# A change to a kernel

A Trainium2 kernel in raw Bass. Each change is traced through the code before it is run; then its result is given, and at the end why.

## The inputs

From the reference program:

~~~python
D_MODEL = 1024
BATCH = 1
SEQ = 512
DEPTH = 2
DEC_BATCH = 8
DEC_SEQ = 8
PAST_LEN = 512
PAGE_SIZE = 128
N_A_LAYERS = DEPTH // 2
N_B_LAYERS = DEPTH - N_A_LAYERS
HGRN_EXPAND = 128
H_A = D_MODEL // HGRN_EXPAND
DK_A = HGRN_EXPAND
DV_A = D_MODEL // H_A
CHUNK_A = 64
H_B = 16
HD_B = D_MODEL // H_B
Q_BLOCK = 128
D_FF = 4 * D_MODEL
EPS = 1e-6
SB_BIAS_INIT = -6.0
kernel_name = 'yoco_hgrn2_stickbreaking_decoder_step'
_drawn_inputs = setup_inputs
def setup_inputs(seed: int = 0) -> dict:
    key = jax.random.key(seed)
    ks = jax.random.split(key, 24)
    f32 = jnp.float32
    n_pages = PAST_LEN // PAGE_SIZE
    n_used = DEC_BATCH * n_pages
    n_pool = n_used + max(n_used // 4, 1)
    nrm = jax.random.normal
    page_table = jax.random.permutation(ks[0], n_pool)[:n_used].reshape(DEC_BATCH, n_pages).astype(jnp.int32)
    return {
        'x_prompt': nrm(ks[1], (BATCH, SEQ, D_MODEL), f32),
        'x_sample': nrm(ks[2], (DEC_BATCH, DEC_SEQ, D_MODEL), f32),
        'state_hgrn': 0.5 * nrm(ks[3], (N_A_LAYERS, DEC_BATCH, H_A, DK_A, DV_A), f32),
        'cache_k': nrm(ks[4], (n_pool, PAGE_SIZE, H_B, HD_B), f32),
        'cache_v': nrm(ks[5], (n_pool, PAGE_SIZE, H_B, HD_B), f32),
        'page_table': page_table,
        'lb_logits': 0.5 * nrm(ks[6], (N_A_LAYERS + 1, D_MODEL), f32),
        'w_in_a': nrm(ks[7], (N_A_LAYERS, D_MODEL, 4 * D_MODEL), f32) * D_MODEL ** -0.5,
        'g_onorm_a': 1.0 + 0.02 * nrm(ks[8], (N_A_LAYERS, D_MODEL), f32),
        'w_out_a': nrm(ks[9], (N_A_LAYERS, D_MODEL, D_MODEL), f32) * D_MODEL ** -0.5,
        'w_kv': nrm(ks[10], (D_MODEL, 2 * D_MODEL), f32) * D_MODEL ** -0.5,
        'g_kv': 1.0 + 0.02 * nrm(ks[11], (D_MODEL,), f32),
        'w_q_b': nrm(ks[12], (N_B_LAYERS, D_MODEL, D_MODEL), f32) * D_MODEL ** -0.5,
        'w_out_b': nrm(ks[13], (N_B_LAYERS, D_MODEL, D_MODEL), f32) * D_MODEL ** -0.5,
        'sb_bias': SB_BIAS_INIT + 0.1 * nrm(ks[19], (N_B_LAYERS, H_B), f32),
        'w_up': nrm(ks[14], (DEPTH, D_MODEL, D_FF), f32) * D_MODEL ** -0.5,
        'w_down': nrm(ks[15], (DEPTH, D_FF, D_MODEL), f32) * D_FF ** -0.5,
        'g_mix': 1.0 + 0.02 * nrm(ks[16], (DEPTH, D_MODEL), f32),
        'g_mlp': 1.0 + 0.02 * nrm(ks[17], (DEPTH, D_MODEL), f32),
        'g_final': 1.0 + 0.02 * nrm(ks[18], (D_MODEL,), f32),
    }
def setup_inputs(seed=0):
    import zlib
    import numpy as np
    out = dict(_drawn_inputs(seed))
    spreads = {}
    factors = {'g_onorm_a': 15.601,
     'g_kv': 21.85,
     'sb_bias': 64.0,
     'g_final': 24.414,
     'g_mlp': 4.853,
     'w_q_b': 8.0,
     'w_out_b': 8.0}
    for name, (base, spread) in spreads.items():
        noise = np.random.default_rng([zlib.crc32(name.encode()), seed]).standard_normal(out[name].shape)
        drawn = base * np.exp(spread * noise) if base else spread * noise
        out[name] = __import__('jax').numpy.asarray(drawn.astype(out[name].dtype))
    for name, factor in factors.items():
        out[name] = (out[name] * factor).astype(out[name].dtype)
    return out
~~~

## The kernel

This version passes the check below. Parts that the changes do not touch are left out, as marked.

~~~python
from contextlib import ExitStack
import concourse.bass as bass
from concourse import mybir
from concourse.alu_op_type import AluOpType as ALU
ACT = mybir.ActivationFunctionType
F32 = mybir.dt.float32
F32R = mybir.dt.float32r
U32 = mybir.dt.uint32
I32 = mybir.dt.int32
P = 128
DM = 1024
NB = DM // P
SEQ = 512
NSEQ = 8
NEW = 8
SMP = NSEQ * NEW
T = SEQ + SMP
HALF = T // 2
CH = 128
NCH = SEQ // CH
H_B = 16
# ... lines 22 to 30 left out
LEVELS = [1, 2, 4, 8, 16, 32, 64]
N_LV = len(LEVELS)
SMP_LEVELS = 3
BK = 32
NQ = P // BK
SMALL = [m for m in LEVELS if m < BK]
N_SM = len(SMALL)
LB0, LB1, GON, GKV, GMIX0, GMIX1, GMLP0, GMLP1, GFIN = range(0, 72, 8)
class Count:
    def __init__(self, sem, base=0, i=0, per=0):
        self.sem, self.base, self.i, self.per, self.k = sem, base, i, per, 0
# ... lines 42 to 49 left out
def yoco_step(nc, x_prompt, x_sample, state_hgrn, cache_k, cache_v, page_table, lb_logits, w_in_a,
# ... lines 51 to 53 left out
    with ctx:
# ... lines 55 to 86 left out
        row_head = sb("row_head", [P, H_B])
# ... lines 88 to 92 left out
        rstd = sb("rstd", [P, T])
        hT = sb("hT", [P, NB, T])
        wraw0, whi0, wlo0 = sb("wraw0", [P, 8, 256]), sb("whi0", [P, 8, 256], F32R), sb("wlo0", [P, 8, 256], F32R)
# ... lines 96 to 102 left out
        xb_hi = sb("xb_hi", [P, NB, T], F32R)
        xb_lo = sb("xb_lo", [P, NB, T], F32R)
# ... lines 105 to 124 left out
        GCOL, GW = [0, 384, 768], [384, 384, 512]
# ... lines 126 to 129 left out
        (kf, vf, khi, klo, qhi, qlo, kr, vr, uh0, ul0, ul1, Am0, tl0, tl1, tl2, tl3) = arena(
            ar, [("kf", [P, T], F32), ("vf", [P, T], F32), ("khi", [P, SEQ], F32R), ("klo", [P, SEQ], F32R),
# ... lines 132 to 145 left out
        nrm, *mlp_t = arena(ar1, [("nrm", [P, NB, T], F32)] + [(f"mlp{i}", [P, T], F32) for i in range(4)])
        relu_t, sqr_t = mlp_t[:2], mlp_t[2:]
        def ps(name, shape):
            return ctx.enter_context(nc.psum_tensor(name, shape, F32))
        acc = [ps(f"acc{s}", [P, 2, 512]) for s in range(2)]
# ... lines 151 to 156 stand in the diff
        raw_landed = [sem(f"raw_landed{s}") for s in range(2)]
        hi_done = sem("hi_done")
        lo_done = sem("lo_done")
        unit_done = sem("unit_done")
        acc_free = [sem(f"acc_free{a}") for a in range(2)]
        x_ready = sem("x_ready")
        vec_landed = sem("vec_landed")
# ... lines 164 to 170 stand in the diff
        pool_chain = sem("pool_chain")
        dve_const = sem("dve_const")
        act_const = sem("act_const")
# ... lines 174 to 177 left out
        xT_read = sem("xT_read")
# ... lines 179 to 210 left out
        U_Q = U_MLP0 + 2 * FCH * NB
        U_OB = U_Q + NB
        U_MLP1 = U_OB + NB
        U_END = U_MLP1 + 2 * FCH * NB
        X_F, X_N0, X_HG, X_N1 = 0, 2 * NB, 3 * NB, 4 * NB
# ... lines 216 to 233 left out
        def accv(a):
            return acc[a][:, :, 0:HALF]
        def t2v(t):
            return t[:].rearrange(tok2, a=2)
# ... lines 238 to 241 left out
        def _(sp):
            def panel(s, Pn, halves, first=False):
                if not first:
                    sp.wait_ge(lo_done, Pn - 1)
                for dst, src in halves:
                    sp.dma_start(dst, src).then_inc(raw_landed[s], 16)
            def plain(s, w, col):
                return [(wraw[s][:, 4 * q:4 * q + 4, :], w(q)[:, :, bass.ds(col, 256)]) for q in range(2)]
            def w_in_halves(s, h):
                parts = [(1, 0), (2, 3)][s]
                return [(wraw[s][:, :, n * P:(n + 1) * P], w_in_v[:, :, part, bass.ts(h, P)])
                        for n, part in enumerate(parts)]
            def square(Pb, w):
                with sp.Fori(0, 2) as i:
                    for s in range(2):
                        panel(s, Pb + 2 * i + s, plain(s, w, 512 * i + 256 * s))
# ... lines 258 to 268 stand in the diff
                for s in range(2):
                    panel(s, 2 * h + s, w_in_halves(s, h))
            square(U_OUT // 2, lambda q: w_out_v[:, 4 * q:4 * q + 4, :])
# ... lines 272 to 284 left out
            def kv_weights(j, a):
                wait(sp, kv_lo, 2 * j + a - 1)
                sp.dma_start(wraw0[:, :, a * P:(a + 1) * P], w_kv_v[:, :, a, bass.ds(j * P, P)]).then_inc(kv_raw[a], 16)
# ... lines 288 to 322 left out
            sp.wait_ge(lo_done, U_OB // 2 - 1)
# ... lines 324 to 327 left out
            sp.wait_ge(lo_done, U_OB // 2)
# ... lines 329 to 332 left out
            sp.wait_ge(unit_done, U_OB)
# ... lines 334 to 360 left out
        def _(pool):
            chain = Count(pool_chain)
            def link(ins):
                pool.wait_ge(pool_chain, chain.inc(ins))
            link(pool.memset(ident[:], 0.0))
            link(pool.affine_select(out=ident[:], in_=ident[:], compare_op=ALU.not_equal, fill=1.0, base=0,
                                    pattern=[[-1, P]], channel_multiplier=1))
            pool.memset(ones[:], 1.0).then_inc(pool_const, 1)
            link(pool.memset(wide[:], 0.0))
            for n, m in enumerate(SMALL):
                link(pool.memset(wide[:, n, :].rearrange("p (b j) -> p b j", j=2 * m)[:, :, m:2 * m], 1.0))
            def level_mask(n, m):
                nb = P // (2 * m)
                v = wide[:, n, :].rearrange("p (b j) -> p b j", j=2 * m)
                link(pool.affine_select(out=v, in_=v, compare_op=ALU.is_ge, fill=0.0, base=0,
# ... lines 376 to 393 stand in the diff
                    ins = pool.tensor_tensor(wlo[s][:, k:k + 2, :], wraw[s][:, k:k + 2, :],
# ... lines 395 to 402 stand in the diff
                link(pool.tensor_copy(masks[rows, N_SM, :], ident[rows, rows]))
            for n in range(2):
                rows = slice(BK * n, BK * n + BK)
                v = seqmask[rows]
                link(pool.memset(v, 1.0))
                link(pool.affine_select(out=v, in_=v, compare_op=ALU.is_ge, fill=0.0, base=0,
# ... lines 409 to 414 stand in the diff
                                        pattern=[[-w, n]], channel_multiplier=1))
                link(pool.affine_select(out=t[:], in_=t[:], compare_op=ALU.is_ge, fill=0.0, base=w - 1,
                                        pattern=[[w, n]], channel_multiplier=-1))
            link(pool.memset(tri_f[:], 1.0))
            link(pool.affine_select(out=tri_f[:], in_=tri_f[:], compare_op=ALU.is_ge, fill=0.0, base=0,
                                    pattern=[[-1, P]], channel_multiplier=1))
            link(pool.memset(neg_f[:], 0.0))
            link(pool.affine_select(out=neg_f[:], in_=neg_f[:], compare_op=ALU.is_ge, fill=NEG, base=-1,
                                    pattern=[[1, P]], channel_multiplier=-1))
            link(pool.memset(neg_s[:], 0.0))
            link(pool.affine_select(out=neg_s[:], in_=neg_s[:], compare_op=ALU.is_ge, fill=NEG, base=-1,
                                    pattern=[[1, SMP]], channel_multiplier=-1))
            v = neg_s[:].rearrange("p (s n) -> p s n", n=NEW)
            pool.affine_select(out=v, in_=v, compare_op=ALU.is_ge, fill=NEG, base=0,
                               pattern=[[-NEW, NSEQ], [0, NEW]], channel_multiplier=1).then_inc(pool_const, 1)
            def split_low(P0, P1):
# ... lines 431 to 437 stand in the diff
                    pool.wait_ge(kv_hi, 2 * j + a + 1)
                    for k in range(0, 8, 4):
                        ins = pool.tensor_tensor(wlo0[:, k:k + 4, cols], wraw0[:, k:k + 4, cols],
                                                 whi0[:, k:k + 4, cols].bitcast(F32), ALU.subtract)
                    ins.then_inc(kv_lo, 1)
            split_low(U_OB // 2, U_END // 2)
        @block.scalar
        def _(act):
            act.preload_act_table_set("natural_log_exp_and_others")
            def wsplit(s, Pn, n_use, first=False):
                act.wait_ge(raw_landed[s], 32 * n_use)
                if not first:
                    act.wait_ge(unit_done, 2 * Pn - 2)
                act.activation(whi[s][:], wraw[s][:], ACT.Copy).then_inc(hi_done, 1)
# ... lines 452 to 458 left out
            def x_squares(c):
                w = P if c < NCH else SMP
                rows = x_rows[:, c, :] if c < NCH else xs_rows[:]
                act.wait_ge(x_landed[c], 16)
                act.activation(x_sq[0:w, c, :], rows, ACT.Square, accum_out=x_ss[0:w, c:c + 1]).then_inc(x_ss_done, 1)
            act.wait_ge(dve_const, 1)
            def first_weights(q):
                ks = slice(4 * q, 4 * q + 4)
# ... lines 467 to 492 stand in the diff
            def squares(ready, m0=0, m1=NB):
                for m in range(m0, m1):
                    ready(m)
                    act.activation(nrm[:, m, :], hT[:, m, :], ACT.Square).then_inc(n_sq, 1)
            def norm_rstd(call):
                act.wait_ge(n_sum, call + 1)
                act.activation(rstd[:].rearrange(tok2, a=2), pL[:, :, 0:HALF], ACT.Ln, scale=1.0 / DM,
                               bias=eps_t[:, 0:1]).then_inc(n_rs, 1)
                act.wait_ge(n_rs, 2 * call + 1)
                act.activation(rstd[:], rstd[:], ACT.Exp, scale=-0.5).then_inc(n_rs, 1)
            def scaled_blocks(ready, call, app, g, dst, m0, m1):
                for m in range(m0, m1):
                    ready(m)
                    act.activation(dst[:, m, :], hT[:, m, :], ACT.Copy, scale=gT[:, g + m:g + m + 1]).then_inc(n_hi, 1)
                    act.activation(nrm[:, m, :], hT[:, m, :], ACT.Square).then_inc(n_sq, 1)
            def h_block(U):
                return lambda m: act.wait_ge(acc_free[m % 2], (U + m) // 2 + 2)
# ... lines 510 to 521 left out
            def log_chain(src, dst, c, want):
                act.wait_ge(*want)
                act.wait_ge(c.sem, c.inc(act.activation(dst[:], src[:], ACT.Exp, scale=-1.0)))
                act.wait_ge(c.sem, c.inc(act.activation(dst[:], dst[:], ACT.Ln, bias=1.0)))
# ... lines 526 to 542 left out
            def values(h):
                act.wait_ge(unit_done, 4 * h + 3)
                act.activation(t2v(vT), accv(0), ACT.Copy).then_inc(acc_free[0], 1)
# ... lines 546 to 575 left out
            def out_squares(p):
# ... lines 577 to 579 left out
                act.activation(oh[:, SEQ:T], pM[:, 0:SMP], ACT.Square).then_inc(o_sq, 1)
            def out_rstd(q):
# ... lines 582 to 589 left out
                act.activation(rstd[:], rstd[:], ACT.Exp, scale=-0.5).then_inc(o_rs, 1)
            def out_hi(q):
                act.wait_ge(o_out, q + 1)
                act.activation(xb_hi[:, bass.ds(q, 1), :].rearrange("p a t -> p (a t)"), oh[:], ACT.Copy).then_inc(ho_hi, 1)
# ... lines 594 to 597 left out
            def head(h, par, products, finish):
# ... lines 599 to 609 left out
                if par is not None:
                    gate_f(h)
                    wsplit(0, 2 * h + 2, h + 2)
# ... lines 613 to 622 left out
            def xa_blocks(m0, m1):
                for m in range(m0, m1):
# ... lines 625 to 628 left out
            wsplit(0, 2, 2)
            gate_q(0)
            xa_blocks(2, NB)
# ... lines 632 to 638 stand in the diff
                head(2 * i, 0, True, True)
                head(2 * i + 1, 1, True, True)
            head(NB, None, True, True)
# ... lines 642 to 644 left out
            def mlp(Ub, Hb, Xh):
                def hidden(c):
                    with act.Fori(0, 2) as i:
                        for s in range(2):
                            for a in range(2):
                                n = Hb + NB * c + 4 * i + 2 * s + a
                                act.wait_ge(acc_free[a], Ub // 2 + 8 * c + 2 * i + s + 2)
                                act.wait_ge(x_ready, Xh + NB * c + 4 * i + 2 * s + a - 1)
                                act.activation(sqr_t[a][:], relu_t[a][:], ACT.Square).then_inc(sqr_done, 1)
                                act.wait_ge(sqr_done, n + 3)
                                act.activation(xb_hi[:, bass.ds(4 * i + 2 * s + a, 1), :].rearrange("p a t -> p (a t)"),
                                               sqr_t[a][:], ACT.Copy).then_inc(hid_hi, 1)
                            wsplit(s, Ub // 2 + 8 * c + 2 * i + s + 2, Ub // 4 + 4 * c + i + 2)
# ... lines 658 to 665 left out
            def kv_blocks(m0, m1):
                for m in range(m0, m1):
                    act.wait_ge(unit_done, U_Q)
                    act.activation(xb_hi[:, m, :], hT[:, m, :], ACT.Copy, scale=gT[:, GKV + m:GKV + m + 1]).then_inc(n_hi, 1)
# ... lines 670 to 673 left out
            def soft3(src, dst, n, sm):
                act.activation(dst, src, ACT.Abs).then_inc(sm, 1)
                act.wait_ge(sm, n + 1)
                act.activation(dst, dst, ACT.Exp, scale=-1.0).then_inc(sm, 1)
                act.wait_ge(sm, n + 2)
                act.activation(dst, dst, ACT.Ln, bias=1.0).then_inc(sm, 1)
            def kv_split(j, a):
                cols = slice(a * P, (a + 1) * P)
                act.wait_ge(kv_raw[a], 16 * j + 16)
                wait(act, kv_done, 2 * j + a - 1)
                act.activation(whi0[:, :, cols], wraw0[:, :, cols], ACT.Copy).then_inc(kv_hi, 1)
# ... lines 685 to 777 left out
            act.wait_ge(unit_done, U_OB - 2)
# ... lines 779 to 792 left out
            for m in range(NB):
                act.wait_ge(AV_free, m + 1)
                act.activation(xb_hi[:, m, 0:SEQ], attn_o[:, m, 0:SEQ], ACT.Copy).then_inc(ao_hi, 1)
            act.wait_ge(kv_stored, 64 * NPAIR)
            act.wait_ge(os_sum, 2)
            act.activation(xb_hi[:, :, SEQ:T], attn_o[:, :, SEQ:T], ACT.Copy).then_inc(ao_hi, 1)
# ... lines 799 to 815 left out
        def _(dve):
            def lo_part(dst, hi, full, sem_hi, count):
                dve.wait_ge(sem_hi, count)
                dve.tensor_tensor(dst, full, hi.bitcast(F32), ALU.subtract).then_inc(x_ready, 1)
            for n in range(2):
                dve.memset(start_mark[0:1, n:n + 1], 0.0).then_inc(sqr_done, 1)
            dve.memset(eps_t[:], EPS).then_inc(acc_free[0], 1)
            dve.memset(x_ss[:], 1.0).then_inc(dve_const, 1)
            dve.memset(Amat[:], 0.0).then_inc(acc_free[1], 1)
# ... lines 825 to 827 left out
            dve.tensor_copy(hT[:, :, SEQ:T], pM[:].rearrange("p (m t) -> p m t", t=SMP)).then_inc(xT_read, 1)
            def x_block(c, b):
                bank = (pL, acc[1])[c % 2]
# ... lines 831 to 862 stand in the diff
            dve.tensor_tensor(small[:, 2 * NB:3 * NB], gT[:, LB0:LB0 + NB], gT[:, LB1:LB1 + NB], ALU.max).then_inc(lbs, 1)
            dve.wait_ge(lbs, 1)
            dve.tensor_tensor(small[:, 0:NB], gT[:, LB0:LB0 + NB], small[:, 2 * NB:3 * NB], ALU.subtract).then_inc(lbs, 1)
            dve.tensor_tensor(small[:, NB:2 * NB], gT[:, LB1:LB1 + NB], small[:, 2 * NB:3 * NB], ALU.subtract).then_inc(lbs, 1)
            def lower_bounds():
# ... lines 868 to 872 left out
                dve.tensor_tensor(small[:, 2 * NB:3 * NB], small[:, 2 * NB:3 * NB], small[:, NB:2 * NB], ALU.mult).then_inc(lbs, 1)
                dve.tensor_tensor(omlb[:], small[:, 3 * NB:4 * NB], small[:, NB:2 * NB], ALU.mult).then_inc(lbs, 1)
                dve.wait_ge(lbs, 6)
                dve.tensor_scalar(lb[:], small[:, 2 * NB:3 * NB], 2.0 ** -60, None, ALU.max).then_inc(lbs, 1)
            def add_square(call, m):
                dve.wait_ge(n_sq, NB * call + m + 1)
                if m > 1:
                    dve.wait_ge(n_tot, (NB - 1) * call + m - 1)
# ... lines 881 to 887 stand in the diff
            def first_values():
                dve.wait_ge(unit_done, 3)
                dve.tensor_tensor(t2v(vT), accv(0), t2v(rstd), ALU.mult).then_inc(acc_free[0], 1)
            def forget_in(h):
                dve.wait_ge(unit_done, 4 * h + 1)
                dve.tensor_scalar(t2v(clf), accv(0), CLAMP, None, ALU.max).then_inc(acc_free[0], 1)
            def forget_mid(h):
                dve.wait_ge(fz_act, 4 * h + 2)
                dve.wait_ge(acc_free[0], 2 * h + 2)
                dve.tensor_tensor(t2[:], clf[:], t1[:], ALU.add).then_inc(fz_dve, 1)
                dve.wait_ge(fz_act, 4 * h + 3)
                dve.tensor_scalar(Fg[:], Fg[:], omlb[:, bass.ds(h, 1)], lb[:, bass.ds(h, 1)], ALU.mult, ALU.add
                                  ).then_inc(fz_dve, 1)
            def forget_keys(h, par):
                dve.wait_ge(fz_act, 4 * h + 4)
                dve.tensor_scalar(K[par][:], t2[:], omlb[:, bass.ds(h, 1)], None, ALU.mult).then_inc(fz_dve, 1)
            def query_in(h):
                dve.wait_ge(unit_done, 4 * h + 2)
                dve.tensor_scalar(t2v(qq), accv(1), CLAMP, None, ALU.max).then_inc(acc_free[1], 1)
            def query_out(h, par):
                dve.wait_ge(q_act, 3 * h + 3)
                dve.wait_ge(acc_free[1], 2 * h + 2)
                dve.tensor_tensor(qq[:], qq[:], tq[:], ALU.mult).then_inc(q_dve, 1)
                dve.wait_ge(q_dve, 2 * h + 1)
                dve.wait_ge(fz_dve, 3 * h + 2)
                dve.tensor_tensor(Q[par][:], qq[:], Fg[:], ALU.mult).then_inc(q_dve, 1)
            def gate_in(p):
                dve.wait_ge(unit_done, 4 * p + 4)
                dve.tensor_scalar(t2v(clo), accv(1), CLAMP, None, ALU.max).then_inc(acc_free[1], 1)
            def gate_out(p):
                dve.wait_ge(og_act, 3 * p + 3)
                dve.wait_ge(acc_free[1], 2 * p + 3)
                dve.scalar_tensor_tensor(out=sgg[:], in0=clo[:], scalar=gT[:, bass.ds(GON + p, 1)], in1=to[:],
                                         op0=ALU.mult, op1=ALU.mult).then_inc(og_dve, 1)
# ... lines 922 to 931 left out
            def fold(p, pp, n):
# ... lines 933 to 944 left out
                dve.tensor_tensor(Kv, Kv, before[:, :, 1:2].to_broadcast([P, nb, m]), ALU.mult).then_inc(lev_up, 1)
                dve.tensor_tensor(Qv, Qv, before[:, :, 0:1].to_broadcast([P, nb, m]), ALU.mult).then_inc(lev_up, 1)
                dve.tensor_tensor(tot[n][:, 0:nb].rearrange("p (b j) -> p b j", j=1), before[:, :, 0:1], before[:, :, 1:2],
                                  ALU.mult).then_inc(lev_up, 1)
            def sample_decay(p, stored):
# ... lines 950 to 953 left out
                dve.tensor_tensor(Sn[:], St0[:], TOT_S.rearrange("p (s a) -> p s a", a=1).to_broadcast([P, NSEQ, P]),
                                  ALU.mult).then_inc(sn_scaled, 1)
# ... lines 956 to 960 left out
            def states(p):
                dve.wait_ge(lev_up, 21 * p + 21)
                dve.wait_ge(L_full, 14 * p + 11)
                for n in range(NCH):
# ... lines 965 to 969 left out
                    ins = dve.scalar_tensor_tensor(out=S[:, n, :], in0=S[:, n - 1, :], scalar=tot[-1][:, n:n + 1], in1=kv,
                                                   op0=ALU.mult, op1=ALU.add)
                    ins.then_inc(s_chain if n < NCH - 1 else L_free[0], 1)
# ... lines 973 to 978 left out
            def out_norm(q):
                dve.wait_ge(o_rs, 2 * q + 2)
                dve.tensor_tensor(oh[:, 0:SEQ], pO[:], rstd[:, 0:SEQ], ALU.mult).then_inc(o_norm, 1)
                dve.tensor_tensor(oh[:, SEQ:T], pM[:, 0:SMP], rstd[:, SEQ:T], ALU.mult).then_inc(M_free, 1)
# ... lines 983 to 985 left out
                dve.tensor_tensor(oh[:], oh[:], sgg[:], ALU.mult).then_inc(o_out, 1)
# ... lines 987 to 1032 left out
                    sample_values(p)
                    states(p)
                    sample_states(p)
            def xa_scaled(m):
                if m >= 4:
                    dve.wait_ge(n_hi, NB * n_app["mix0"] + m - 3)
                dve.scalar_tensor_tensor(out=xn[m % 4][:], in0=hT[:, m, :], scalar=gT[:, GMIX0 + m:GMIX0 + m + 1],
                                         in1=rstd[:], op0=ALU.mult, op1=ALU.mult).then_inc(n_xf, 1)
            def xa_low(m):
                dve.wait_ge(n_xf, m + 1)
                lo_part(xa_lo[:, m, :], xa_hi[:, m, :], xn[m % 4][:], n_hi, NB * n_app["mix0"] + m + 1)
            dve.wait_ge(rs0_full, 1)
            dve.tensor_copy(rstd[:, 0:SEQ], pL[:, 0, :]).then_inc(rs0_read, 1)
            dve.tensor_copy(rstd[:, SEQ:T], pL[:, 1, 0:SMP]).then_inc(rs0_read, 1)
# ... lines 1047 to 1049 left out
            xa_scaled(0)
            dve.wait_ge(lbs, 8)
            forget_mid(0)
            xa_scaled(1)
            xa_low(0)
            forget_keys(0, 0)
# ... lines 1056 to 1071 stand in the diff
                head(2 * i, 0, True, True)
                head(2 * i + 1, 1, True, True)
            head(NB, None, True, True)
            out_norm(NB - 1)
            out_lo(NB - 1)
            def add_to_h(Ub):
                with dve.Fori(0, 4) as i:
                    for a in range(2):
                        hv = hT[:, bass.ds(2 * i + a, 1), :].rearrange("p o (a b) -> p (o a) b", a=2)
                        dve.wait_ge(unit_done, Ub + 2 * i + a + 1)
                        dve.tensor_tensor(hv, hv, accv(a), ALU.add).then_inc(acc_free[a], 1)
            def add_to_h_last(Ub, call, app=None, g=None):
                for m in range(NB):
                    hv = hT[:, m, :].rearrange(tok2, a=2)
                    dve.wait_ge(unit_done, Ub + m + 1)
                    dve.tensor_tensor(hv, hv, accv(m % 2), ALU.add).then_inc(acc_free[m % 2], 1)
# ... lines 1088 to 1095 left out
            def mlp(Ub, Hb, call, hid_hi_t, hid_lo_t, next_norm, next_app=None, next_g=None):
                def hidden(c):
                    with dve.Fori(0, 4) as i:
                        for a in range(2):
# ... lines 1100 to 1103 left out
                            dve.scalar_tensor_tensor(out=t2v(relu_t[a]), in0=accv(a), scalar=0.0, in1=t2v(rstd), op0=ALU.max,
                                                     op1=ALU.mult).then_inc(acc_free[a], 1)
# ... lines 1106 to 1118 left out
            for m in range(NB):
                dve.wait_ge(unit_done, U_Q + m + 1)
                dve.tensor_tensor(qT[:, m, :].rearrange(tok2, a=2), accv(m % 2), t2v(rstd), ALU.mult).then_inc(acc_free[m % 2], 1)
                if m < 4:
                    scaled_low(n_app["kv"], GKV, 4 + m, xb_hi, xb_lo)
            dve.wait_ge(unit_done, U_OB)
            dve.memset(QB[:], 0.0).then_inc(qb_zero, 1)
            dve.memset(qnew[:], 0.0).then_inc(qb_zero, 1)
            dve.tensor_tensor(bias_m[:], bias_h[:], row_head[:], ALU.mult).then_inc(row_chain, 1)
# ... lines 1128 to 1145 left out
            def kv_copy(j, a):
# ... lines 1147 to 1151 left out
                dve.tensor_tensor(t2v((kf, vf)[a]), accv(0), t2v(rstd), ALU.mult).then_inc(kv_free, 1)
            def k_low(j):
                dve.wait_ge(k_hi, j + 1)
                dve.wait_ge(kv_free, 2 * j + 1)
                dve.tensor_tensor(klo[:], kf[:, 0:SEQ], khi[:].bitcast(F32), ALU.subtract).then_inc(kq_lo, 1)
# ... lines 1157 to 1172 left out
            def new_logits(j):
# ... lines 1174 to 1179 left out
                for hh in range(2):
                    ins = dve.tensor_scalar(zbN[:, hh, :], zbN[:, hh, :], bias_h[0:SMP, bass.ds(2 * j + hh, 1)], None, ALU.add)
# ... lines 1182 to 1191 left out
            def new_out(j):
                dve.wait_ge(n_pe, 2 * j + 2)
                for hh in range(2):
                    rows = slice(64 * hh, 64 * hh + 64)
                    ins = dve.tensor_copy(newO[rows, bass.ds(j, 1), :].rearrange("p a t -> p (a t)"),
# ... lines 1197 to 1211 left out
            def u_low(j, n):
                g, hh = divmod(n, 2)
                cols = slice(GCOL[g], GCOL[g] + GW[g])
# ... lines 1215 to 1336 left out
            dve.tensor_tensor(pastO[:], pastO[:], newE[:], ALU.mult).then_inc(os_sum, 1)
            dve.wait_ge(os_sum, 1)
            dve.wait_ge(n_dve, 6 * NPAIR)
            dve.tensor_tensor(attn_o[:, :, SEQ:T], pastO[:], newO[:], ALU.add).then_inc(os_sum, 1)
            for m in range(NB):
                dve.wait_ge(ao_hi, m + 1)
                dve.tensor_tensor(xb_lo[:, m, 0:SEQ], attn_o[:, m, 0:SEQ], xb_hi[:, m, 0:SEQ].bitcast(F32), ALU.subtract
                                  ).then_inc(x_ready, 1)
# ... lines 1345 to 1351 left out
            for m in range(NB):
                dve.scalar_tensor_tensor(out=nrm[:, m, :], in0=hT[:, m, :], scalar=gT[:, GFIN + m:GFIN + m + 1],
                                         in1=rstd[:], op0=ALU.mult, op1=ALU.mult).then_inc(n_xf, 1)
# ... lines 1355 to 1362 left out
        def _(pe):
            def unit(s, a, Pn, x_hi, x_lo, Xb):
                unit_part(s, a, Pn, x_hi, x_lo, Xb, 0, 8)
            def unit_part(s, a, Pn, x_hi, x_lo, Xb, k0, k1):
                if k0 == 0:
                    pe.wait_ge(acc_free[a], Pn + 1)
                for k in range(k0, k1):
                    pe.wait_ge(x_ready, Xb + k + 1)
                    for n, (w, x) in enumerate(((whi, x_hi), (whi, x_lo), (wlo, x_hi))):
                        for hf in range(2):
                            last = pe.matmul(acc[a][:, hf, 0:HALF], w[s][:, k, a * P:(a + 1) * P],
                                             x[:, k, hf * HALF:(hf + 1) * HALF], start=(k == 0 and n == 0),
                                             stop=(k == 7 and n == 2))
                if k1 == 8:
                    last.then_inc(unit_done, 1)
            def panel(s, Pn, x_hi, x_lo, Xb):
                pe.wait_ge(lo_done, Pn + 1)
                for a in range(2):
                    unit(s, a, Pn, x_hi, x_lo, Xb)
# ... lines 1382 to 1385 left out
            pe.wait_ge(pool_const, 1)
# ... lines 1387 to 1390 left out
            def x_transposed(c):
                bank = (pL, acc[1])[c % 2]
                pe.wait_ge(x_landed[c], 16)
                for b in range(2):
                    if c > 1:
                        pe.wait_ge(xT_read, 2 * (c - 2) + b + 2)
                    for m in range(4):
# ... lines 1398 to 1422 stand in the diff
                pe.wait_ge(n_tot, (NB - 1) * (call + 1))
                for hf in range(2):
                    last = pe.matmul(pL[:, hf, 0:HALF], ones[:], nrm[:, 0, hf * HALF:(hf + 1) * HALF],
# ... lines 1426 to 1432 left out
            def values_T(p):
                bank_free(0, p)
                pe.wait_ge(acc_free[0], 2 * p + 3)
# ... lines 1436 to 1464 left out
            def keys_T(p, pp):
# ... lines 1466 to 1473 left out
                pe.transpose(pM[0:SMP, P:2 * P], K[pp][:, SEQ:T], ident[:]).then_inc(M_full, 1)
# ... lines 1475 to 1506 left out
            def out_sums(p):
# ... lines 1508 to 1511 left out
                pe.matmul(pM[:, SMP:2 * SMP], ones[:], oh[:, SEQ:T], start=True, stop=True).then_inc(M_full, 1)
# ... lines 1513 to 1529 left out
            def projections(h):
                def fill(n0, n1):
                    for n in range(n0, n1):
                        (s, a), k = divmod(n // 8, 2), n % 8
                        if (a, k) == (0, 0):
# ... lines 1535 to 1543 stand in the diff
                for c in range(NCH):
# ... lines 1545 to 1554 stand in the diff
                head_products(2 * i, 0, projections(2 * i + 1), HEAD_AT)
            OUT_ORDER = [(a, k) for a in range(2) for k in range(NB - 2)] + [(0, NB - 2), (1, NB - 2)]
            def out_fill(n0, n1):
                for n in range(n0, n1):
                    a, k = OUT_ORDER[n]
                    if n == 0:
                        pe.wait_ge(lo_done, U_OUT // 2 + 1)
                    unit_part(0, a, U_OUT // 2, xb_hi, xb_lo, X_HG, k, k + 1)
            head_products(NB - 1, 1, out_fill, [0, 2, 3, 4, 5, 6, 7, 8, 9, 10, 11, 12, 13, 13, 14])
            for a in range(2):
                unit_part(0, a, U_OUT // 2, xb_hi, xb_lo, X_HG, NB - 1, NB)
            panel(1, U_OUT // 2 + 1, xb_hi, xb_lo, X_HG)
            for s in range(2):
                panel(s, U_OUT // 2 + 2 + s, xb_hi, xb_lo, X_HG)
            def panel_and_norm(Pn, x_hi, x_lo, Xb, call):
                pe.wait_ge(lo_done, Pn + 1)
                unit(0, 0, Pn, x_hi, x_lo, Xb)
                norm_sum(call)
                unit(0, 1, Pn, x_hi, x_lo, Xb)
# ... lines 1574 to 1593 left out
            def kv_fill(j, k0, k1):
                for n in range(k0, k1):
# ... lines 1596 to 1599 left out
                    pe.wait_ge(x_ready, X_KV + k + 1)
# ... lines 1601 to 1807 left out
~~~

## The check

Each version is built for the chip and then run in the instruction-level simulator with its race detector on. The run must end, and the outputs must be finite and agree with the reference within bounds. A version can fail by a data race, a semaphore race, a deadlock, NaN or inf, wrong values, a read of memory that it has not written, or a refusal by the build. The simulator fills memory that was never written with NaN and refuses most reads of bytes that still belong to an earlier tile.

## Change 1, to the kernel above

~~~diff
--- before.py
+++ after.py
@@ -151,6 +151,7 @@
         pL = ps("pL", [P, 2, 512])
         pM = ps("pM", [P, 512])
         pO = ps("pO", [P, 512])
+        F_COLS = [(0, 2 * P), (2 * P, T)]
         TB, ZB = acc[1][:, 0, :], acc[1][:, 1, :]
         def sem(name):
             return ctx.enter_context(nc.semaphore(name))
@@ -164,7 +165,7 @@
         bias_landed = sem("bias_landed")
         x_landed = [sem(f"x_landed{c}") for c in range(NCH + 1)]
         f_landed = [sem(f"f_landed{q}") for q in range(2)]
-        first_hi, first_lo = sem("first_hi"), sem("first_lo")
+        first_hi, first_lo, first_q = sem("first_hi"), sem("first_lo"), sem("first_q")
         x_ss_done, x_rs_done, diag_done, rs0_full, rs0_read, clamped = (sem(n) for n in (
             "x_ss_done", "x_rs_done", "diag_done", "rs0_full", "rs0_read", "clamped"))
         pool_const = sem("pool_const")
@@ -258,11 +259,12 @@
             def x_chunk(c):
                 sp.dma_start(x_rows[:, c, :], x_prompt[0, c * P:(c + 1) * P, :]).then_inc(x_landed[c], 16)
             sp.dma_start(xs_rows[:], x_sample.rearrange("s n d -> (s n) d")).then_inc(x_landed[NCH], 16)
-            for c in range(NCH - 1):
+            for c in range(2):
                 x_chunk(c)
             for q in range(2):
                 sp.dma_start(wraw0[:, 4 * q:4 * q + 4, 0:P], w_in_v[:, 4 * q:4 * q + 4, 1, 0:P]).then_inc(f_landed[q], 16)
-            x_chunk(NCH - 1)
+            for c in range(2, NCH):
+                x_chunk(c)
             panel(0, 0, [(wraw0[:, 4 * q:4 * q + 4, P:2 * P], w_in_v[:, 4 * q:4 * q + 4, 0, 0:P]) for q in range(2)], first=True)
             panel(1, 1, w_in_halves(1, 0), first=True)
             with sp.Fori(1, NB) as h:
@@ -376,18 +378,10 @@
                                         pattern=[[-2 * m, nb], [0, 2 * m]], channel_multiplier=1))
                 link(pool.affine_select(out=v, in_=v, compare_op=ALU.is_ge, fill=0.0, base=m - 1,
                                         pattern=[[2 * m, nb], [0, 2 * m]], channel_multiplier=-1))
-            level_mask(0, SMALL[0])
-            for k in range(0, 8, 2):
-                pool.wait_ge(first_hi, k // 4 + 1)
-                pool.tensor_tensor(wlo0[:, k:k + 2, 0:P], wraw0[:, k:k + 2, 0:P], whi0[:, k:k + 2, 0:P].bitcast(F32),
-                                   ALU.subtract).then_inc(first_lo, 1)
+            for n, m in enumerate(SMALL):
+                level_mask(n, m)
             pool.wait_ge(raw_landed[0], 32)
-            link(pool.tensor_copy(whi0[:, :, P:2 * P], wraw0[:, :, P:2 * P]))
-            for k in range(0, 8, 2):
-                ins = pool.tensor_tensor(wlo0[:, k:k + 2, P:2 * P], wraw0[:, k:k + 2, P:2 * P],
-                                         whi0[:, k:k + 2, P:2 * P].bitcast(F32), ALU.subtract)
-            ins.then_inc(lo_done, 1)
-            level_mask(1, SMALL[1])
+            pool.tensor_copy(whi0[:, :, P:2 * P], wraw0[:, :, P:2 * P]).then_inc(first_q, 1)
             def split_low_panel(s, Pn):
                 pool.wait_ge(hi_done, Pn)
                 for k in range(0, 8, 2):
@@ -395,8 +389,6 @@
                                              whi[s][:, k:k + 2, :].bitcast(F32), ALU.subtract)
                 ins.then_inc(lo_done, 1)
             split_low_panel(1, 1)
-            for n in range(2, N_SM):
-                level_mask(n, SMALL[n])
             for i in range(NQ):
                 rows = slice(BK * i, BK * i + BK)
                 link(pool.tensor_copy(masks[rows, 0:N_SM, :], wide[rows, :, rows]))
@@ -409,6 +401,10 @@
                                         pattern=[[-NEW, NSEQ // 2]], channel_multiplier=1))
                 link(pool.affine_select(out=v, in_=v, compare_op=ALU.is_ge, fill=0.0, base=NEW - 1,
                                         pattern=[[NEW, NSEQ // 2]], channel_multiplier=-1))
+            ready = pool.memset(row_head[:], 1.0)
+            ready.then_inc(pool_const, 1)
+            pool.wait_ge(pool_const, 2)
+            split_low_panel(0, 2)
             for t, w, n in ((row_head, NEW, H_B), (row_pair, 2 * NEW, NPAIR)):
                 link(pool.memset(t[:], 1.0))
                 link(pool.affine_select(out=t[:], in_=t[:], compare_op=ALU.is_ge, fill=0.0, base=0,
@@ -431,7 +427,8 @@
                 with pool.Fori(P0 // 2, P1 // 2) as i:
                     for s in range(2):
                         split_low_panel(s, 2 * i + s)
-            split_low(2, U_OB // 2)
+            split_low_panel(1, 3)
+            split_low(4, U_OB // 2)
             with pool.Fori(0, NPAIR) as j:
                 for a in range(2):
                     cols = slice(a * P, (a + 1) * P)
@@ -467,26 +464,27 @@
                 act.wait_ge(f_landed[q], 16)
                 act.activation(whi0[:, ks, 0:P], wraw0[:, ks, 0:P], ACT.Copy).then_inc(first_hi, 1)
             def first_high(hf, m0, m1):
-                cols = slice(hf * HALF, (hf + 1) * HALF)
+                cols = slice(*F_COLS[hf])
                 for m in range(m0, m1):
-                    act.wait_ge(xT_read, 2 * NCH - 2 + 2 * hf + m // 4)
+                    act.wait_ge(xT_read, 4 + 4 * hf + m // 4)
                     act.activation(xb_hi[:, m, cols], hT[:, m, cols], ACT.Copy, scale=gT[:, GMIX0 + m:GMIX0 + m + 1]
                                    ).then_inc(n_hi, 1)
             x_squares(NCH)
-            for c in range(NCH - 1):
+            for c in range(2):
                 x_squares(c)
             first_weights(0)
             act.wait_ge(dve_const, 2)
             first_high(0, 0, 2)
             first_weights(1)
             first_high(0, 2, NB)
-            x_squares(NCH - 1)
             first_high(1, 0, NB)
+            wsplit(1, 1, 1, first=True)
+            for c in range(2, NCH):
+                x_squares(c)
             act.wait_ge(x_ss_done, NCH + 1)
             act.activation(x_rs[:], x_ss[:], ACT.Ln, scale=1.0 / DM, bias=eps_t[:, 0:1]).then_inc(x_rs_done, 1)
             act.wait_ge(x_rs_done, 1)
             act.activation(x_rs[:], x_rs[:], ACT.Exp, scale=-0.5).then_inc(x_rs_done, 1)
-            wsplit(1, 1, 1, first=True)
             act.wait_ge(lbs, 3)
             act.activation(small[:, 2 * NB:4 * NB], small[:, 0:2 * NB], ACT.Exp).then_inc(lbs_act, 1)
             act.dma_start(St0[:], state_hgrn[0, :, 0].rearrange("s k v -> k s v")).then_inc(s0_landed, 16)
@@ -632,7 +630,7 @@
             act.activation(ones_r[:], ones[:], ACT.Copy).then_inc(act_const, 1)
             act.activation(ident_r[:], ident[:], ACT.Copy).then_inc(act_const, 1)
             head(1, 1, True, False)
-            act.wait_ge(pool_const, 2)
+            act.wait_ge(pool_const, 3)
             act.activation(tri_r[:], tri_f[:], ACT.Copy).then_inc(tri_done, 1)
             act.activation(neg_r[:], neg_f[:], ACT.Copy).then_inc(tri_done, 1)
             with act.Fori(1, NB // 2) as i:
@@ -831,32 +829,45 @@
                 dve.wait_ge(xT_full, 2 * c + b + 2)
                 dve.tensor_copy(hT[:, 4 * b:4 * b + 4, c * P:(c + 1) * P], bank[:, b, :].rearrange("p (m t) -> p m t", t=P)
                                 ).then_inc(xT_read, 1)
-            for c in range(2):
-                for b in range(2):
-                    x_block(c, b)
+            for b in range(2):
+                x_block(0, b)
             dve.wait_ge(vec_T, 1)
             dve.tensor_copy(gT[:], pO[:, 0:72]).then_inc(dve_const, 1)
             dve.tensor_copy(bias_h[:], pO[:, 72:72 + H_B]).then_inc(dve_const, 1)
             for b in range(2):
-                x_block(2, b)
+                x_block(1, b)
             def scaled_low(app, g, m, hi, lo):
                 dve.wait_ge(n_hi, NB * app + m + 1)
                 dve.scalar_tensor_tensor(out=lo[:, m, :], in0=hT[:, m, :], scalar=gT[:, g + m:g + m + 1],
                                          in1=hi[:, m, :].bitcast(F32), op0=ALU.mult, op1=ALU.subtract).then_inc(x_ready, 1)
-            def first_low(hf):
-                cols = slice(hf * HALF, (hf + 1) * HALF)
-                for m in range(NB):
+            def first_low(hf, m0, m1):
+                cols = slice(*F_COLS[hf])
+                for m in range(m0, m1):
                     dve.wait_ge(n_hi, NB * hf + m + 1)
                     dve.scalar_tensor_tensor(out=xb_lo[:, m, cols], in0=hT[:, m, cols], scalar=gT[:, GMIX0 + m:GMIX0 + m + 1],
                                              in1=xb_hi[:, m, cols].bitcast(F32), op0=ALU.mult, op1=ALU.subtract
                                              ).then_inc(x_ready, 1)
+            def first_weights_low(q):
+                ks = slice(4 * q, 4 * q + 4)
+                dve.wait_ge(first_hi, q + 1)
+                dve.tensor_tensor(wlo0[:, ks, 0:P], wraw0[:, ks, 0:P], whi0[:, ks, 0:P].bitcast(F32), ALU.subtract
+                                  ).then_inc(first_lo, 1)
+            first_weights_low(0)
             dve.wait_ge(dve_const, 2)
-            dve.wait_ge(xT_read, 2 * NCH - 1)
-            first_low(0)
+            dve.wait_ge(xT_read, 5)
+            first_low(0, 0, 2)
+            first_weights_low(1)
+            first_low(0, 2, 4)
             for b in range(2):
-                x_block(NCH - 1, b)
+                x_block(2, b)
+            first_low(0, 4, NB)
+            for b in range(2):
+                x_block(3, b)
             dve.wait_ge(xT_read, 2 * NCH + 1)
-            first_low(1)
+            first_low(1, 0, NB)
+            dve.wait_ge(first_q, 1)
+            dve.tensor_tensor(wlo0[:, :, P:2 * P], wraw0[:, :, P:2 * P], whi0[:, :, P:2 * P].bitcast(F32), ALU.subtract
+                              ).then_inc(lo_done, 1)
             dve.wait_ge(x_rs_done, 2)
             for c in range(NCH + 1):
                 dve.tensor_scalar(diag[:, c, :], ident[:], x_rs[:, c:c + 1], None, ALU.mult).then_inc(diag_done, 1)
@@ -881,7 +892,12 @@
                 dve.tensor_tensor(nrm[:, 0, :], nrm[:, 0, :], nrm[:, m, :], ALU.add).then_inc(n_tot, 1)
             def first_gate(dst, a, n, unit):
                 dve.wait_ge(unit_done, unit)
-                dve.tensor_tensor(t2v(dst), accv(a), t2v(rstd), ALU.mult).then_inc(acc_free[a], 1)
+                if unit == 1:
+                    for hf, (c0, c1) in enumerate(F_COLS):
+                        last = dve.tensor_tensor(dst[:, c0:c1], acc[a][:, hf, 0:c1 - c0], rstd[:, c0:c1], ALU.mult)
+                    last.then_inc(acc_free[a], 1)
+                else:
+                    dve.tensor_tensor(t2v(dst), accv(a), t2v(rstd), ALU.mult).then_inc(acc_free[a], 1)
                 dve.wait_ge(acc_free[a], (unit - 1) // 2 + 2)
                 dve.tensor_scalar(dst[:], dst[:], CLAMP, None, ALU.max).then_inc(clamped, 1)
                 dve.wait_ge(clamped, n)
@@ -1056,16 +1072,18 @@
             xa_low(1)
             xa_scaled(2)
             first_gate(qq, 1, 2, 2)
-            xa_scaled(3)
+            for m in range(3, 6):
+                xa_scaled(m)
             xa_low(2)
             query_out(0, 0)
             xa_low(3)
             first_values()
-            for m in range(4, NB):
-                xa_scaled(m)
-                if m > 4:
-                    xa_low(m - 1)
-            xa_low(NB - 1)
+            xa_low(4)
+            xa_scaled(6)
+            xa_low(5)
+            xa_scaled(7)
+            xa_low(6)
+            xa_low(7)
             dve.wait_ge(pool_const, 2)
             head(1, 1, True, False)
             with dve.Fori(1, NB // 2) as i:
@@ -1398,25 +1416,27 @@
                         last = pe.transpose(bank[:, b, m * P:(m + 1) * P], x_rows[:, c, (4 * b + m) * P:(4 * b + m + 1) * P],
                                             ident[:])
                     last.then_inc(xT_full, 1)
-            for c in range(2):
-                x_transposed(c)
+            x_transposed(0)
             pe.wait_ge(vec_landed, 96)
             pe.transpose(pO[:, 0:72], vec_rows[:], ident[0:72, 0:72])
             pe.wait_ge(bias_landed, 16)
             pe.matmul(pO[:, 72:72 + H_B], ones[0:1, :], bias_row[:], start=True, stop=True).then_inc(vec_T, 1)
-            x_transposed(2)
+            x_transposed(1)
             def first_half(hf, k0, k1):
+                c0, c1 = F_COLS[hf]
                 for k in range(k0, k1):
                     pe.wait_ge(x_ready, NB * hf + k + 1)
-                    pe.wait_ge(first_lo, k // 2 + 1)
+                    pe.wait_ge(first_lo, k // 4 + 1)
                     for n, (w, x) in enumerate(((whi0, xb_hi), (whi0, xb_lo), (wlo0, xb_hi))):
-                        last = pe.matmul(acc[0][:, hf, 0:HALF], w[:, k, 0:P], x[:, k, hf * HALF:(hf + 1) * HALF],
-                                         start=(k == 0 and n == 0), stop=(k == 7 and n == 2))
+                        last = pe.matmul(acc[0][:, hf, 0:c1 - c0], w[:, k, 0:P], x[:, k, c0:c1], start=(k == 0 and n == 0),
+                                         stop=(k == 7 and n == 2))
                 if (hf, k1) == (1, 8):
                     last.then_inc(unit_done, 1)
             pe.wait_ge(acc_free[0], 1)
-            first_half(0, 0, 4)
-            x_transposed(NCH - 1)
+            first_half(0, 0, 2)
+            x_transposed(2)
+            first_half(0, 2, 4)
+            x_transposed(3)
             first_half(0, 4, 8)
             first_half(1, 0, 8)
             def norm_sum(call):
@@ -1535,9 +1555,6 @@
                             pe.wait_ge(lo_done, 2 * h + s + 1)
                         unit_part(s, a, 2 * h + s, xa_hi, xa_lo, X_N0, k, k + 1)
                 return fill
-            def first_unit(s, a, ready, need):
-                pe.wait_ge(ready, need)
-                unit(s, a, s, xb_hi, xb_lo, X_F + NB)
             def first_rstd():
                 pe.wait_ge(diag_done, NCH + 1)
                 pe.wait_ge(xT_read, 2 * NCH + 1)
@@ -1545,10 +1562,13 @@
                     pe.matmul(pL[:, 0, c * P:(c + 1) * P], ones[:], diag[:, c, :], start=True, stop=True)
                 pe.matmul(pL[:, 1, 0:SMP], ones[0:SMP, :], diag[0:SMP, NCH, 0:SMP], start=True, stop=True).then_inc(rs0_full, 1)
             HEAD_AT = [0, 3, 5, 8, 11, 14, 16, 19, 21, 24, 26, 27, 28, 30, 32]
+            pe.wait_ge(lo_done, 1)
+            unit_part(0, 1, 0, xb_hi, xb_lo, X_F + NB, 0, 4)
             first_rstd()
-            first_unit(0, 1, lo_done, 1)
+            unit_part(0, 1, 0, xb_hi, xb_lo, X_F + NB, 4, 8)
+            pe.wait_ge(lo_done, 2)
             for a in range(2):
-                first_unit(1, a, lo_done, 2)
+                unit(1, a, 1, xb_hi, xb_lo, X_F + NB)
             head_products(0, 0, projections(1), HEAD_AT)
             with pe.Fori(1, NB // 2) as i:
                 head_products(2 * i - 1, 1, projections(2 * i), HEAD_AT)
~~~

### Trace

1. The diff in order.
- `F_COLS` splits the 576 columns as (0,256) and (256,576); widths 256 and 320.
- New semaphore `first_q`.
- SP: two x chunks, then the first weights, then chunks 2 and 3.
- Pool: all five level masks first. The splits of `wlo0[..0:P]` and `wlo0[..P:2P]` leave Pool; the `whi0[..P:2P]` copy now increments `first_q`. `split_low_panel(0, 2)` and `(1, 3)` are pulled out of the loop, and `pool_const` gains an extra increment.
- ACT: `first_high` thresholds; `wsplit(1, 1, 1)` moved up; later squares; `pool_const` 3.
- DVE: block order, `first_weights_low`, the `lo_done` increment, `first_gate`, and the order of `xa_scaled`/`xa_low`.
- PE: transposes interleaved, `first_half` by `F_COLS`, and `unit_part(0, 1, 0, ...)` around `first_rstd`.

2. `xT_read` thresholds. The sample copy gives 1, block (0,0) 2, (0,1) 3, (1,0) 4, (1,1) 5, (2,0) 6, (2,1) 7, (3,0) 8, (3,1) 9. `act.wait_ge(xT_read, 4 + 4 * hf + m // 4)` asks 4 and 5 for half 0, which needs chunks 0 and 1 only (256 columns). It asks 8 and 9 for half 1. DVE's own reads follow `dve.wait_ge(xT_read, 5)` and `2 * NCH + 1` = 9. The column split agrees with the counts.

3. Does the interleaving deadlock? PE `first_half(0, 0, 2)` needs `x_ready` 2 and `first_lo` 1. DVE gives `first_lo` 1 after `first_hi` 1, and `x_ready` 2 after `n_hi` 2. ACT issues `first_weights(0)` and `first_high(0, 0, 2)` after `xT_read` 4, which chunk 1 supplies. PE `x_transposed(2)` waits `xT_read` 2 and 3, already given. `first_half(0, 2, 4)` needs `x_ready` 4 and `first_lo` 3//4+1 = 1. DVE reaches this after `first_hi` 2. `x_transposed(3)` waits 4 and 5. DVE then does block 2, lows 4..7 (`n_hi` 8) and block 3; PE's `first_half(0, 4, 8)` asks `first_lo` 2 and `x_ready` 8. Half 1 ends with `x_ready` 16. No cycle appears.

4. PSUM: `acc[0][:, hf, 0:c1 - c0]` takes at most 320 fp32, 1280 of the bank's 2048 bytes. `first_gate` with `unit == 1` reads 256 and 320 columns from the same places. Its increment rides on the second operation; the Trainium skill's ScalarE/VectorE page on PSUM states that the VectorE queue is strict FIFO. The panel 1 unit's wait `acc_free[0]` ≥ 2 follows that increment.

5. The new DVE `tensor_tensor` on `wlo0`: SBUF operands all on partitions 0..127, F32R output as in the existing `xb_lo` writes. `whi0[..P:2P]` is written by Pool's copy, and DVE waits `first_q` 1. The raw bytes are ordered through Pool's `raw_landed[0]` wait. The operands are legal and the sources are ready.

6. Who increments `lo_done`? The old code had Pool alone: panel 0's subtraction with `ins.then_inc(lo_done, 1)`, then `split_low_panel(1, 1)`, so value 1 meant panel 0 and value 2 both. Now panel 0's increment is on DVE: `dve.tensor_tensor(wlo0[:, :, P:2 * P], ...).then_inc(lo_done, 1)`. Panel 1's stays on Pool in `split_low_panel(1, 1)`. Are the two ordered?

7. Pool's path to its increment: `first_q` is incremented by Pool's own copy, not awaited by it. Then `pool.wait_ge(hi_done, 1)`, from ACT's `wsplit(1, 1, 1, first=True)`. That ACT instruction follows `first_high(1, 0, NB)` and `raw_landed[1]` ≥ 32. `first_high` waits `xT_read` 9, which DVE gives before `first_low(1, 0, NB)`. Nothing on this path waits for DVE's `lo_done` instruction.

8. The DVE path: `first_low(1, 0, NB)` waits `n_hi` 16, then `first_q` 1, then the subtraction. `first_q` comes before Pool's panel 1 work, so DVE does not wait for that either. The two increments are concurrent: either may take `lo_done` from 0 to 1.

9. Which waits take value 1? PE has `pe.wait_ge(lo_done, 1)` before `unit_part(0, 1, 0, xb_hi, xb_lo, X_F + NB, 0, 4)`, which reads `wlo0[:, k, P:2P]`. If Pool's increment is first, PE reads bytes that DVE may still be writing. SP's `panel(0, 2, ...)` waits `lo_done` ≥ 2 - 1 = 1 before a DMA over `wraw0`, which DVE's subtraction may still be reading. Both waits can be met by the wrong increment. PE's `x_ready` waits reach 16 only, which is before the subtraction, so they do not close it.

10. Timing by size: DVE subtracts 1024 elements per partition; Pool must follow a 2048-element ACT copy and then four 512-element subtractions. DVE will usually arrive first, so values may come out right. That is a likelihood, not an order. No semaphore establishes it.

11. `acc[1]` is written by `unit_part(0, 1, 0, ...)` before `first_rstd`'s `xT_read` 9 wait. Its own wait is `acc_free[1]` ≥ 1, met by the `Amat` memset. Is chunk 3's read of `acc[1]` finished? `x_ready` 9 and later come from `first_low(1)`, after DVE's `xT_read` 9 wait; half 1's matmuls already needed it. This one is closed without `lo_done`.

12. Remaining places. `pool_const` goes 1 (`ones`), 2 (`ready`, after the chained mask links), 3 (end); DVE's 2 covers the masks and ACT's 3 covers `tri_f`. `split_low_panel(0, 2)` needs `hi_done` 2 from `wsplit(0, 2, 2)`, which precedes ACT's `pool_const` 3 wait, so there is no cycle. `row_head` is read by DVE after `unit_done` U_OB, which depends on later Pool panels. Reuse of `xn`: `xa_scaled(4)` and `(5)` follow `xa_low(0)` and `(1)`; `(6)` follows `xa_low(2)` and `(7)` `xa_low(3)`, and each waits `n_hi` for ACT's read. Parts of ACT's `xa_blocks` are left out.

13. Weighing: the column split, slots and thresholds hold. The fault is `lo_done`, raised by DVE and Pool with no order, while PE and SP wait for value 1 meaning panel 0. It is present on every schedule as an ambiguous wait; the overlaps on `wlo0` and `wraw0` follow only on some schedules. The forecast is a semaphore race on `lo_done`, with a data race as the second possibility.

Verdict before the run: it fails with a semaphore race (chance of passing: 5 in 100).

### Result

The version failed with a semaphore race.

~~~text
SemaphoreRace: SP (I-11890) waits for semaphore $103 lo_done >= 1, which can be met by DVE (I-3309) (incremented it to 1) and also by Pool (I-1273) (incremented it to 2): on hardware the wait may pass after either.
~~~

## Trying a fix

Steps 6 to 9 found it: DVE's I-3309 and Pool's I-1273 raise `lo_done` to 1 and 2 unordered, so SP's wait for 1 is ambiguous; PE's wait for 1 is exposed likewise. Pool must wait for DVE's increment before `split_low_panel(1, 1)`, which cures both waits.

~~~diff
--- before.py
+++ after.py
@@ -389,4 +389,5 @@
                                              whi[s][:, k:k + 2, :].bitcast(F32), ALU.subtract)
                 ins.then_inc(lo_done, 1)
+            pool.wait_ge(lo_done, 1)
             split_low_panel(1, 1)
             for i in range(NQ):
~~~

Pool's increment now follows the one that SP and PE count, and every later one is Pool's own. The DVE subtraction needs `first_q`, which Pool issues before the new wait, and nothing from the panel 1 split or the masks after it, so no cycle appears. No count changes. The main risk is a second fault behind the first, perhaps storage shared in left-out lines and touched by the moved ACT work. Chance of passing: 86 in 100.

The patched version failed with a data race.

~~~text
RaceCondition: Single-core race (core 0)
WRITE(sgg_102) without proper synchronization with prior op READ(sgg_102) which is DVE instruction #72, but this WRITE is only synchronized with DVE instructions through #70.
Prior Instruction I-3378 : DVE TensorTensor wait:S[n_hi]>=20 out=[dt.float32r@xa_lo_79_set+1728:[[4608, 128], [1, 576]]] in=[dt.float32@sgg_102_set:[[576, 128], [1, 576]], dt.float32@xa_hi_78_set+1728:[[4608, 128], [1, 576]]] op=AluOpType.subtract  update:S[x_ready]++1
[cut]
~~~

### A second try, on top of the first

The `lo_done` race is gone; a fault that it hid now shows. The read, I-3378 (DVE #72), is `xa_low(3)`: offset 1728 is 3 × 576. Its input `sgg` is thus the storage of `xn[3]`, and the cut message does not name the writer. It is likely `xa_scaled(7)`, the next printed write of `xn[7 % 4]`. `query_out` stands just before `xa_low(3)`, and its `q_dve` wait covers its first product, which by count is #70. Formerly `xa_scaled(5)` followed `xa_low(3)`, so the `n_xf` 6 wait in `xa_low(5)` covered that read. The change moved `xa_scaled(5)` ahead of it. `xa_scaled(6)` still follows it, so a wait for `n_xf` 7 restores the order. `xa_scaled(6)` itself reuses `xn[2]`, whose read `xa_low(2)` the `q_dve` wait covers.

~~~diff
--- before.py
+++ after.py
@@ -1083,4 +1083,5 @@
             xa_scaled(6)
             xa_low(5)
+            dve.wait_ge(n_xf, 7)
             xa_scaled(7)
             xa_low(6)
~~~

`n_xf` reaches 7 at `xa_scaled(6)`, which DVE has already issued after `xa_low(3)`, so the wait adds no cycle and changes no count. The eighth increment comes after it. Slots 0 and 1 are reused after the `clamped` wait in `first_gate`, past their reads. What remains is the chance that the cut message means another writer of `sgg`, or that a third fault lies behind. Chance of passing: 87 in 100.

The patched version passed the check.

The run confirms both waits together; the patched version was not run on a chip. It supports `xa_scaled(7)` as the writer, though the wait would cover any later DVE write there too; that `sgg` is the storage of `xn[3]` follows from the message and the printed `xa_low`. The faults are cured. Pool's wait orders more than it must: it also holds panel 1's four subtractions, where only the increment needs it, and gives up their overlap with DVE's split.

## Why change 1 failed

For a wait for at least a count, an increment that it does not count is safe when it is ordered after the wait or after the increments counted; here Pool's had neither order. The first message bears this out: the wait may pass after either. In the passing kernel both increments were Pool's, panel 0's first, with the `link` waits of `level_mask(1, SMALL[1])` between them.

A chip could be harmed: if Pool came first, SP could overwrite `wraw0` during DVE's read, and PE could read an unfinished `wlo0` (not run).

The second fault has its own rule: where a slot is read and then written again by compute instructions, a wait must cover the slot's last read or a later compute instruction of that read's engine, or, where that read is on the same engine, an explicit drain must stand between them; the check asks this within one engine too. `xn` has four slots, and its waits on `n_hi` cover ACT's read alone. DVE's own read was covered only through other waits, which the new order of `xa_scaled` and `xa_low` shifted. That this second fault would harm a chip is not shown.

The trace in hindsight. Steps 6 to 9 decided the first failure and hold. Step 3 is inexact in one place: ACT's `first_weights(0)` waits for `f_landed[0]`, and only `first_high(0, 0, 2)` waits for `xT_read` 4. Step 10's expectation that DVE arrives first was a guess from sizes; the message's counts agree with it for that run only.

Step 12 judged the reuse of `xn` by issue order and ACT's read. That was not enough: the second run reports a race on the storage of `xn[3]` after `xa_low(3)`. Issue order put `xa_scaled(7)` later, but no wait before it covered that read. The patched version supplies one with `n_xf` 7. Step 13's claim that the slots hold falls with it. The data race that step 13 ranked second was a consequence of `lo_done`, not this one.

To carry over. When a change moves one of a semaphore's increments to another engine, check, for each wait for an intermediate value, that every increment it does not count is ordered after that wait or after the increments it counts. When it reorders the uses of a reused slot, find again the wait that covers the last read, even on one engine.
